# Shorter old weight ring before the down projection, with one eight-product quadruple of the first column pair moved into the middle of the sevens

A Trainium2 kernel in raw Bass, reviewed for correctness before it was run.

## The reference

~~~python
import jax, jax.numpy as jnp
from jax import lax
import numpy as np
D_MODEL = 2048
BATCH = 1
SEQ = 256
DEPTH = 1
CHUNK = 64
EPS = 1e-6
ATTN_HEADS = 16
ATTN_KV_HEADS = 2
ATTN_HEAD_DIM = 64
ATTN_GROUP = ATTN_HEADS // ATTN_KV_HEADS
ATTN_WIDTH = ATTN_HEADS * ATTN_HEAD_DIM
ATTN_KV_WIDTH = ATTN_KV_HEADS * ATTN_HEAD_DIM
WINDOW = 128
WINDOW_CHUNKS = WINDOW // CHUNK
HG_WIDTH = D_MODEL - ATTN_WIDTH
HG_EXPAND = 128
HG_HEADS = HG_WIDTH // HG_EXPAND
HG_KEY_DIM = HG_EXPAND
HG_VAL_DIM = HG_WIDTH // HG_HEADS
HG_KEY_WIDTH = HG_HEADS * HG_KEY_DIM
D_MIX = ATTN_WIDTH + HG_WIDTH
D_FF = 5632
CONV_WIDTH = 3
SPLIT_SIZES = (ATTN_WIDTH, ATTN_KV_WIDTH, ATTN_KV_WIDTH, HG_KEY_WIDTH, HG_KEY_WIDTH, HG_WIDTH, HG_WIDTH)
SPLIT_POINTS = tuple(int(s) for s in np.cumsum(SPLIT_SIZES)[:-1])
D_IN_PROJ = int(sum(SPLIT_SIZES))
kernel_name = "hybrid_swa_hgrn2_convffn"
def rms_norm(x, gain):
    xf = x.astype(jnp.float32)
    y = xf * lax.rsqrt(jnp.mean(xf * xf, axis=-1, keepdims=True) + EPS)
    return (y * gain.astype(jnp.float32)).astype(x.dtype)
def alibi_slopes(n_heads):
    return jnp.asarray(np.array([2.0 ** (-8.0 * (h + 1) / n_heads) for h in range(n_heads)], dtype=np.float32))
def sliding_window_attention(q, k, v, q_gain, k_gain, sinks):
    B, S = q.shape[0], q.shape[1]
    nc = S // CHUNK
    qc = rms_norm(q.reshape(B, nc, CHUNK, ATTN_KV_HEADS, ATTN_GROUP, ATTN_HEAD_DIM), q_gain)
    kc = rms_norm(k.reshape(B, nc, CHUNK, ATTN_KV_HEADS, ATTN_HEAD_DIM), k_gain)
    vc = v.reshape(B, nc, CHUNK, ATTN_KV_HEADS, ATTN_HEAD_DIM)
    def band(t):
        tp = jnp.pad(t, ((0, 0), (WINDOW_CHUNKS - 1, 0), (0, 0), (0, 0), (0, 0)))
        return jnp.concatenate([tp[:, j:j + nc] for j in range(WINDOW_CHUNKS)], axis=2)
    kb, vb = band(kc), band(vc)
    scores = jnp.einsum('bnqhgd,bnkhd->bnhgqk', qc, kb).astype(jnp.float32) * (ATTN_HEAD_DIM ** -0.5)
    chunk_idx = jnp.arange(nc)
    q_pos = chunk_idx[:, None] * CHUNK + jnp.arange(CHUNK)[None, :]
    k_pos = (chunk_idx[:, None] - (WINDOW_CHUNKS - 1)) * CHUNK + jnp.arange(WINDOW)[None, :]
    dist = jnp.abs(q_pos[:, :, None] - k_pos[:, None, :]).astype(jnp.float32)
    valid = k_pos >= 0
    slopes = alibi_slopes(ATTN_HEADS).reshape(ATTN_KV_HEADS, ATTN_GROUP)
    scores = scores - slopes[None, None, :, :, None, None] * dist[None, :, None, None, :, :]
    scores = jnp.where(valid[None, :, None, None, None, :], scores, -1e30)
    sink = jnp.broadcast_to(sinks.astype(jnp.float32).reshape(1, 1, ATTN_KV_HEADS, ATTN_GROUP, 1, 1),
                            scores.shape[:-1] + (1,))
    probs = jax.nn.softmax(jnp.concatenate([scores, sink], axis=-1), axis=-1)[..., :-1]
    out = jnp.einsum('bnhgqk,bnkhd->bnqhgd', probs.astype(vb.dtype), vb)
    return out.reshape(B, S, ATTN_WIDTH)
def hgrn2(q, f, i, g, lower_bound, norm_gain):
    B, S = q.shape[0], q.shape[1]
    nc = S // CHUNK
    out_dtype = q.dtype
    qf = jax.nn.silu(q.astype(jnp.float32))
    forget = lower_bound + (1.0 - lower_bound) * jax.nn.sigmoid(f.astype(jnp.float32))
    kf = 1.0 - forget
    log_f = jnp.log(forget)
    def to_chunks(t, d):
        return t.reshape(B, nc, CHUNK, HG_HEADS, d).transpose(1, 0, 3, 2, 4)
    xs = (to_chunks(qf, HG_KEY_DIM), to_chunks(kf, HG_KEY_DIM),
          to_chunks(log_f, HG_KEY_DIM), to_chunks(i.astype(jnp.float32), HG_VAL_DIM))
    causal = jnp.tril(jnp.ones((CHUNK, CHUNK), dtype=bool))
    def step(state, inp):
        q_c, k_c, lf_c, v_c = inp
        b = jnp.cumsum(lf_c, axis=-2)
        rel = b[..., :, None, :] - b[..., None, :, :]
        decay = jnp.exp(jnp.where(causal[:, :, None], rel, -jnp.inf))
        scores = jnp.einsum('bhtd,bhsd,bhtsd->bhts', q_c, k_c, decay)
        intra = jnp.einsum('bhts,bhsv->bhtv', scores, v_c)
        inter = jnp.einsum('bhtd,bhdv->bhtv', q_c * jnp.exp(b), state)
        b_last = b[..., -1:, :]
        new_state = (jnp.exp(b_last)[..., 0, :, None] * state
                     + jnp.einsum('bhsd,bhsv->bhdv', k_c * jnp.exp(b_last - b), v_c))
        return new_state, intra + inter
    state0 = jnp.zeros((B, HG_HEADS, HG_KEY_DIM, HG_VAL_DIM), jnp.float32)
    _, ys = lax.scan(step, state0, xs)
    o = ys.transpose(1, 0, 3, 2, 4).reshape(B, S, HG_HEADS, HG_VAL_DIM)
    o = rms_norm(o, norm_gain)
    o = o * jax.nn.silu(g.astype(jnp.float32)).reshape(B, S, HG_HEADS, HG_VAL_DIM)
    return o.reshape(B, S, HG_WIDTH).astype(out_dtype)
def conv_ffn(h, w_up, conv_w, conv_b, w_down):
    S = h.shape[1]
    u = h @ w_up
    up = jnp.pad(u, ((0, 0), (CONV_WIDTH - 1, 0), (0, 0)))
    u = sum(conv_w[j] * up[:, j:j + S] for j in range(CONV_WIDTH)) + conv_b
    a, b = jnp.split(u, 2, axis=-1)
    return (jax.nn.silu(a) * b) @ w_down
def setup_inputs(seed: int = 0) -> dict:
    key = jax.random.key(seed)
    ks = jax.random.split(key, 16)
    nrm = jax.random.normal
    return {
        "x": nrm(ks[0], (BATCH, SEQ, D_MODEL), jnp.float32),
        "attn_norm": 1.0 + 0.02 * nrm(ks[1], (DEPTH, D_MODEL), jnp.float32),
        "w_in": nrm(ks[2], (DEPTH, D_MODEL, D_IN_PROJ), jnp.float32) * D_MODEL ** -0.5,
        "q_norm": 1.0 + 0.02 * nrm(ks[3], (DEPTH, ATTN_HEAD_DIM), jnp.float32),
        "k_norm": 1.0 + 0.02 * nrm(ks[4], (DEPTH, ATTN_HEAD_DIM), jnp.float32),
        "attn_sinks": 0.5 * nrm(ks[5], (DEPTH, ATTN_HEADS), jnp.float32),
        "hg_lb_logits": 0.5 * nrm(ks[6], (DEPTH + 1, HG_KEY_WIDTH), jnp.float32),
        "hg_norm": 1.0 + 0.02 * nrm(ks[7], (DEPTH, HG_VAL_DIM), jnp.float32),
        "w_out": nrm(ks[8], (DEPTH, D_MIX, D_MODEL), jnp.float32) * D_MIX ** -0.5,
        "ffn_norm": 1.0 + 0.02 * nrm(ks[9], (DEPTH, D_MODEL), jnp.float32),
        "w_ffn_up": nrm(ks[10], (DEPTH, D_MODEL, 2 * D_FF), jnp.float32) * D_MODEL ** -0.5,
        "ffn_conv_w": nrm(ks[11], (DEPTH, CONV_WIDTH, 2 * D_FF), jnp.float32) * CONV_WIDTH ** -0.5,
        "ffn_conv_b": 0.01 * nrm(ks[12], (DEPTH, 2 * D_FF), jnp.float32),
        "w_ffn_down": nrm(ks[13], (DEPTH, D_FF, D_MODEL), jnp.float32) * D_FF ** -0.5,
    }
def reference(x, attn_norm, w_in, q_norm, k_norm, attn_sinks, hg_lb_logits, hg_norm, w_out,
              ffn_norm, w_ffn_up, ffn_conv_w, ffn_conv_b, w_ffn_down):
    lower_bounds = jnp.cumsum(jax.nn.softmax(hg_lb_logits.astype(jnp.float32), axis=0), axis=0)
    for l in range(DEPTH):
        h = rms_norm(x, attn_norm[l])
        p = h @ w_in[l]
        aq, ak, av, hq, hf, hi, hg = jnp.split(p, SPLIT_POINTS, axis=-1)
        attn_out = sliding_window_attention(aq, ak, av, q_norm[l], k_norm[l], attn_sinks[l])
        hg_out = hgrn2(hq, hf, hi, hg, lower_bounds[l], hg_norm[l])
        mix = jnp.concatenate([attn_out, hg_out], axis=-1)
        x = x + mix @ w_out[l]
        h = rms_norm(x, ffn_norm[l])
        x = x + conv_ffn(h, w_ffn_up[l], ffn_conv_w[l], ffn_conv_b[l], w_ffn_down[l])
    return x
_drawn_inputs = setup_inputs
def setup_inputs(seed=0):
    import zlib
    import numpy as np
    out = dict(_drawn_inputs(seed))
    spreads = {}
    factors = {'attn_norm': 3.967,
     'q_norm': 8.0,
     'k_norm': 8.0,
     'attn_sinks': 8.0,
     'hg_norm': 6.236,
     'ffn_norm': 11.593,
     'ffn_conv_b': 24.499}
    for name, (base, spread) in spreads.items():
        noise = np.random.default_rng([zlib.crc32(name.encode()), seed]).standard_normal(out[name].shape)
        drawn = base * np.exp(spread * noise) if base else spread * noise
        out[name] = __import__('jax').numpy.asarray(drawn.astype(out[name].dtype))
    for name, factor in factors.items():
        out[name] = (out[name] * factor).astype(out[name].dtype)
    return out
~~~

## The kernel before

This version passed the check below.

Parts that the change does not touch are left out, as marked.

~~~python
import concourse.bass as bass
from concourse import mybir
from contextlib import ExitStack
F32 = mybir.dt.float32
F32R = mybir.dt.float32r
I32 = mybir.dt.int32
ACT = mybir.ActivationFunctionType
ALU = mybir.AluOpType
AX = mybir.AxisListType.X
P = 128
D_MODEL, SEQ, CHUNK = 2048, 256, 64
EPS = 1e-6
HEADS, KV_HEADS, HEAD_DIM = 16, 2, 64
HG_HEADS, HG_DIM = 8, 128
D_FF, CONV = 5632, 3
KT = D_MODEL // P
KT_FF = D_FF // P
TT = SEQ // P
RING = 4
HALF_UNIT = 512
FREE = 1
BANK_PAIRS = 2
GC = 256
GT = 512
Q_GROUPS = HEADS * HEAD_DIM // GC
PAIRS = HG_HEADS // 2
COL_Q, COL_KV = 0, HEADS * HEAD_DIM
COL_HQ = COL_KV + 2 * KV_HEADS * HEAD_DIM
COL_HF = COL_HQ + HG_HEADS * HG_DIM
COL_HI = COL_HF + HG_HEADS * HG_DIM
COL_HG = COL_HI + HG_HEADS * HG_DIM
BLOCK = 4
LEVELS = [4, 8, 16, 32, 64]
MASKED_LEVELS = LEVELS[:-1]
NARROW = 32
NL = len(LEVELS)
HALF = P // 2
UP_GROUPS = D_FF // GC
OUT_GROUPS = D_MODEL // GT
COLUMN_TILES = [slice(0, HALF), slice(HALF, P)]
NARROW_TILES = [slice(k, k + NARROW) for k in range(0, P, NARROW)]
CHUNKS = KT // 4
Q_F0 = 1 + Q_GROUPS
QUADS_OUT = KT // 8
Q_OUT = Q_F0 + 4 * PAIRS
Q_UP = Q_OUT + QUADS_OUT * OUT_GROUPS
Q_DOWN = Q_UP + 2 * UP_GROUPS
QUADRUPLES = KT_FF // 2
COLUMN_PAIRS = OUT_GROUPS // 2
PATTERNS = ["CCCCSSSSSSSSSSSSSSSSSc", "CcSSSSSSSDSSSSSSSSSSCc"]
KINDS = "".join(PATTERNS)
SEVENS = PATTERNS[0].count("S")
SEVEN_AT = [[at for at, kind in enumerate(pattern) if kind == "S"] for pattern in PATTERNS]
EIGHT_AT = [[at for at, kind in enumerate(pattern) if kind != "S"] for pattern in PATTERNS]
RESIDENT_SUMS = 14
PARKED_SUMS = SEVENS - RESIDENT_SUMS
LAST_PARKED_TURN = 7
FIRST_PARKED_TURN = LAST_PARKED_TURN - PARKED_SUMS + 1
SEVEN_ORDER = [*range(FIRST_PARKED_TURN), *range(RESIDENT_SUMS, SEVENS), *range(FIRST_PARKED_TURN, RESIDENT_SUMS)]
LAST_SUM_IN_DRAM = [SEVEN_ORDER[turn] for turn in range(SEVENS) if turn % 3]
K_PAIR_AT = [[SEVEN_ORDER[SEVEN_AT[pair].index(at)] if at in SEVEN_AT[pair] else SEVENS + EIGHT_AT[pair].index(at)
              for at in range(QUADRUPLES)] for pair in range(COLUMN_PAIRS)]
ADDED_BEHIND = (23, "a")
MERGE_BEHIND = [(22, "a"), (43, "b")]
OLD_RING = 4
SLOTS = 4
SUM_3_AT, SUM_4_AT = 6, 5
SMALL_SLOT = SLOTS - 1
def slots_in_turn():
    slot_of, turn = [None] * OLD_RING, 0
    for kind in KINDS[OLD_RING:]:
        if kind in "CD":
            slot_of.append(SMALL_SLOT)
        else:
            slot_of.append(turn % SMALL_SLOT)
            turn += 1
    return slot_of
SLOT_OF = slots_in_turn()
HI_SLOTS = 2
SUM_STEP = (8, 3)
FIRST_SUM_UNIT, SUM_PAUSES = 20, [(30, 38), (110, 120)]
SCRATCH = 1024
G_OUT = 0
G_UP = G_OUT + OUT_GROUPS
G_DOWN = G_UP + 2 * UP_GROUPS
KEYS = 2 * P
PENALTIES = 12
FAR = -1e34
ROW = P * 4
EXP_MAX = 2.0 ** 62
FORGET_MIN = 2.0 ** -63
def hybrid_layer(nc, x, attn_norm, w_in, q_norm, k_norm, sinks, lb_logits, hg_norm, w_out,
                 ffn_norm, w_up, conv_w, conv_b, w_down, out):
    ctx = ExitStack()
    with ctx:
        def sb(name, shape, dt=F32):
            return ctx.enter_context(nc.sbuf_tensor(name, shape, dt))
        def sem(name):
            return ctx.enter_context(nc.semaphore(name))
# ... lines 100 to 117 left out
        N_SMALL = 2 * HG_HEADS + 3 + 2 * KT
        N_CONV = 2 * D_FF // P
# ... lines 120 to 133 left out
        X_GAIN = [0, KT]
        LB = 2 * KT
        Q_GAIN = LB + 2 * HG_HEADS
        K_GAIN = Q_GAIN + 1
        HG_GAIN = Q_GAIN + 2
        C_BIAS = N_SMALL
# ... lines 140 to 167 left out
        U = sb_at(place, "U", [P, 2, SEQ + 2])
        C = sb_at(place, "C", [P, 2, 2, SEQ])
# ... lines 170 to 172 left out
        FE = sb_at(place, "FE", [P, 2, SEQ])
        setup_place = list(place)
        QE = sb_at(place, "QE", [P, 2, SEQ])
        GE = sb_at(place, "GE", [P, TT, GC])
        OG = sb_at(place, "OG", [P, TT, 2, P])
        V = sb_at(place, "V", [P, TT, 2 * P])
        SG = sb_at(place, "SG", [P, 2 * SEQ])
        SQ = sb_at(place, "SQ", [P, 2 * SEQ])
        RS = sb_at(place, "RS", [P, 2 * SEQ])
        ST = sb_at(place, "ST", [P, 2, 3, P])
        shared = list(place)
        K = sb_at(place, "K", [P, 2, SEQ])
        LF = sb_at(place, "LF", [P, 2 * SEQ])
        B = sb_at(place, "B", [P, 2 * SEQ])
        XK = sb_at(place, "XK", [P, NL, 2 * SEQ])
        QB = sb_at(place, "QB", [P, 2 * SEQ])
        KB = sb_at(place, "KB", [P, 2 * SEQ])
        twice_centre = sb_at(place, "twice_centre", [P, 2 * SEQ // BLOCK])
        ahead_of_e = list(place)
        E = sb_at(place, "E", [P, NL + 1, 2, 2 * SEQ // 2])
# ... lines 193 to 198 left out
        QN = sb_at(place, "QN", [P, 2, SEQ])
        PR = sb_at(place, "PR", [P, 4, KEYS])
        top = sb_at(place, "top", [P, 4, TT])
        place = list(setup_place)
        PT = sb_at(place, "PT", [P, 2, 2, 2, 2, P])
# ... lines 204 to 218 left out
        PARKED_IN_SMALL = 2 * PARKED_SUMS - 1
# ... lines 220 to 222 left out
        sums_in_dram = nc.dram_tensor("s_parked", (P, PARKED_SUMS * 2 * 3 * P), F32)
# ... lines 224 to 233 left out
        u_sums = nc.dram_tensor("u_sums", (SEVENS * 3 * P, 2 * GT), F32)
        u_sums_v = u_sums.ap().rearrange("(n j p) (c m) -> n j p c m", j=3, p=P, m=GT)
        u_rows = u_sums.ap().rearrange("(n j p) m -> n j p m", j=3, p=P)
        parked = nc.dram_tensor("x2_parked", (SEQ, D_MODEL), F32)
        parked_v = parked.ap().rearrange("(t p) n -> p t n", p=P)
        bank = [ctx.enter_context(nc.psum_tensor(f"bank{i}", [P, 512], F32)) for i in range(8)]
# ... lines 240 to 317 left out
        X_BANKS = 7
# ... lines 319 to 331 left out
        IG_QUADS = [Q_F0 + 4 * j + c for j in range(PAIRS) for c in (2, 3)]
        OF_I, OF_G = slice(0, GC), slice(GC, 2 * GC)
        CROSS, WITHIN = slice(P, 2 * P), 2 * P
# ... lines 335 to 342 left out
        def is_seven(pair, at):
            return PATTERNS[pair][at] == "S"
        def seven_of(pair, at):
            return pair * SEVENS + SEVEN_AT[pair].index(at)
        def last_sum_in_dram(q):
            pair, at = divmod(q, QUADRUPLES)
            return is_seven(pair, at) and K_PAIR_AT[pair][at] in LAST_SUM_IN_DRAM
        def fourth_sums_loaded(q):
            n = sum(last_sum_in_dram(m) and SLOT_OF[m] == SLOT_OF[q] for m in range(OLD_RING, q + 1))
            return 16 * n
        def piece_number(q, piece):
            return Q_DOWN * RING + 2 * q + "ab".index(piece)
        def parts_of(q):
            return "xyz" if is_seven(*divmod(q, QUADRUPLES)) else "ab"
        def part_number(q, part):
            return Q_DOWN * RING + sum(len(parts_of(n)) for n in range(q)) + parts_of(q).index(part)
        def last_part_in(q, piece, same_place, blocks):
            last = []
            for n in range(*blocks(q, piece).indices(7)):
                users = [part_number(m, p) for m in range(OLD_RING, q) if same_place(m) for p in parts_of(m)
                         if n in range(*blocks(m, p).indices(7))]
                if users:
# ... lines 365 to 368 left out
        def hi_part_before(q, piece):
            return last_part_in(q, piece, lambda m: m % HI_SLOTS == q % HI_SLOTS, blocks_of)
        LAST_OLD = part_number(OLD_RING - 1, "b")
        def last_old_in(units):
            return max(n for n in range(LAST_OLD - RING + 1, LAST_OLD + 1) if n % RING in units)
        def blocks_of(q, piece):
            if is_seven(*divmod(q, QUADRUPLES)):
# ... lines 376 to 392 left out
        def hi_slot(q, piece):
            return hi_slots[q % HI_SLOTS][:, blocks_of(q, piece), :]
        def in_large_slot(q):
            return KINDS[q] in "cd"
        def loaded_of(q, piece):
            return (four_loaded if in_large_slot(q) else down_loaded)[piece][SLOT_OF[q]]
        def down_loads(q, piece):
            n = sum(2 if is_seven(*divmod(m, QUADRUPLES)) and piece == "a" else 1 for m in range(OLD_RING, q + 1)
                    if SLOT_OF[m] == SLOT_OF[q] and in_large_slot(m) == in_large_slot(q))
            return 16 * n
        def wait_for_down(engine, q, loads):
# ... lines 404 to 420 left out
        SUMS_BACK_AT = [5, 5]
        X2_BACK_AT = [[14, 16, 18, 20], [13, 15, 17, 19]]
        FIRST_HALF, SECOND_HALF = slice(0, GT // 2), slice(GT // 2, GT)
        def last_half(pair):
            return bank_q5(pair)[:, FIRST_HALF]
        AS_MERGED = [(1, 0), (0, 0), (0, 1), (1, 1)]
        LAST_BANKS = [(b, t) for b in range(2) for t in range(TT)]
# ... lines 428 to 432 left out
        def _(sp):
# ... lines 434 to 477 left out
            with sp.Fori(0, OUT_GROUPS) as n:
                for c in range(QUADS_OUT):
                    for i in range(RING):
                        load_unit(n * QUADS_OUT + Q_OUT + c, i, w_out_v, 8 * c + 2 * i, 2, n * GT, GT)
            with sp.Fori(0, UP_GROUPS) as g:
                load_channels(g * 2 + Q_UP, w_up_v, g * GC)
                load_channels(g * 2 + Q_UP + 1, w_up_v, g * GC + D_FF)
            def fetch_sums(pair):
                if pair == 0:
                    sp.wait_ge(gated_lo, UP_GROUPS)
                    sp.wait_ge(sum_parked, 16 * PARKED_SUMS)
                else:
# ... lines 490 to 495 left out
            def fetch_x2(pair, part):
                if part == 0 and pair == 0:
                    sp.wait_ge(x2_parked, 16 * OUT_GROUPS)
                t, b = X2_PARTS[part]
# ... lines 500 to 509 left out
            def wait_for_slot(q, part):
                before = raw_part_before(q, part)
                if before is not None:
                    wait_until_used(sp, before)
                elif SLOT_OF[q] == 2:
                    wait_until_used(sp, last_old_in({"a": (0, 1), "x": (0, 1), "y": (1, 2), "z": (2,), "b": (2, 3)}[part]))
                elif SLOT_OF[q] == SMALL_SLOT and part == "b":
                    wait_until_used(sp, last_old_in((3,)))
            def load_seven(pair, at):
# ... lines 519 to 531 left out
            def load_four(pair, at):
                q = q_of(pair, at)
                for r, piece in enumerate("ab"):
                    wait_for_slot(q, piece)
                    sp.dma_start(raw_of(q, piece), w_down_v[:, 2 * K_PAIR_AT[pair][at] + r, :, pair, :])\
                        .then_inc(loaded_of(q, piece), 16)
            for q in range(OLD_RING):
                load_old(q)
            wait_until_used(sp, Q_DOWN * RING - 1)
            sp.wait_ge(sums_added, 16 * (2 * SEVENS + len(LAST_SUM_IN_DRAM)))
            for pair in range(COLUMN_PAIRS):
                for at in range(QUADRUPLES):
                    if q_of(pair, at) < OLD_RING:
                        continue
                    if is_seven(pair, at):
# ... lines 547 to 628 left out
        def _(act):
# ... lines 630 to 717 left out
            def copy_halves(quad, n, banks):
                act.wait_ge(units_used, (quad + 2) * RING)
                if n == 0:
                    act.wait_ge(k_normed, 1)
                elif n <= Q_GROUPS:
                    act.wait_ge(w_in_taken, n + 1)
                else:
# ... lines 725 to 779 left out
            def sigmoid_rest(n):
# ... lines 781 to 783 left out
                act.activation(SG[:, :], SG[:, :], ACT.Exp, scale=-1.0).then_inc(sg_made, 1)
            def q_slot(j, quad, attention_ends=False):
                sigmoid_exp(Q_F0 + 2 * j + 1, SG[:, :])
                make_hi(quad + 1, 0)
# ... lines 788 to 825 left out
            def g_slot(j, quad):
                for i in range(RING):
                    make_hi(quad + 1, i)
            def f_slot_of_next(j, quad, last=False):
                act.wait_ge(units_used, (quad + 1) * RING)
                for t in range(TT):
# ... lines 832 to 887 left out
            act.wait_ge(x_summed, 2)
            for t in range(TT):
                inverse_rms(t, TT + t)
            act.preload_act_table_set("silu_and_others")
            make_hi(Q_UP + 1, 2)
            spread_row(1)
            make_hi(Q_UP + 1, 3)
            def last_tap(n, ab, g):
                act.wait_ge(groups_evacuated, n + BANK_PAIRS + G_UP + 1)
                for c in range(2):
                    col = g * 2 + ab * (N_CONV // 2) + c
                    act.activation(C[:, ab, c, :], U[:, c, 2:SEQ + 2], ACT.Identity,
                                   scale=cols[:, bass.ds(col + conv_col(2), 1)],
                                   bias=cols[:, bass.ds(col + C_BIAS, 1)]).then_inc(tap2, 1)
            def a_work(g, quad):
                make_hi(quad, 0)
                act.wait_ge(ab_made, g + FREE)
                last_tap(g * 2, 0, g)
                make_hi(quad, 1)
                act.wait_ge(tap0, g * 4 + 2)
                a = C[:, 0, :, :].rearrange("p c t -> p (c t)")
                act.activation(a, a, ACT.Silu).then_inc(silu_a, 1)
                for i in range(2, RING):
                    make_hi(quad, i)
            def b_work(g, quad):
                make_hi(quad, 0)
                last_tap(g * 2 + 1, 1, g)
                make_hi(quad, 1)
                make_hi(quad, 2)
                act.wait_ge(ab_made, g + 1 + FREE)
                act.copy(gated[:, bass.ds(g * 2, 2), 0:SEQ], C[:, 1, :, :]).then_inc(gated_hi, 1)
                make_hi(quad, 3)
            def hi_of_sums(g):
                blocks = C[:, 1, :, :].rearrange("p c (t m) -> p (c t) m", t=TT)
                if g == 7:
                    act.wait_ge(x2_parked, 16 * OUT_GROUPS)
                if g > RESIDENT_SUMS:
                    act.wait_ge(sum_parked, 16 * (g - RESIDENT_SUMS))
                act.wait_ge(s_made, g + 1)
                act.copy(gated[:, 2 * g, P:2 * P], blocks[:, 0, :])
                act.copy(s_tiles[g][0][:, :, :], blocks[:, 1:4, :]).then_inc(s_rounded, 1)
            def park_sums(g):
                act.wait_ge(s_split, g + 1)
                act.dma_start(sums_in_dram_v[:, g - RESIDENT_SUMS, :, :], at_the_end.bitcast(F32))\
                    .then_inc(sum_parked, 16)
            for g in range(SEVENS + 1):
                a_work(g, g * 2 + Q_UP + 2)
                if g > RESIDENT_SUMS:
                    park_sums(g - 1)
                b_work(g, g * 2 + Q_UP + 3)
                if g < SEVENS:
                    hi_of_sums(g)
            with act.Fori(SEVENS + 1, UP_GROUPS - 1) as g:
                a_work(g, g * 2 + Q_UP + 2)
                b_work(g, g * 2 + Q_UP + 3)
            a_work(UP_GROUPS - 1, Q_DOWN)
            act.wait_ge(sum_parked, 16 * PARKED_SUMS)
            b_work(UP_GROUPS - 1, Q_DOWN + 1)
            def hi_of(pair, at):
                q = q_of(pair, at)
                for part in parts_of(q):
                    if part == "z":
                        act.wait_ge(sums_of_block_made, seven_of(pair, at) + 1)
                        if last_sum_in_dram(q):
                            act.wait_ge(fourth_loaded[SLOT_OF[q]], fourth_sums_loaded(q))
                    else:
                        wait_for_down(act, q, {"x": "a", "y": "b"}.get(part, part))
                    if q == OLD_RING:
                        of_raw = last_old_in({"x": (0, 1), "y": (1, 2), "z": (2, 3)}[part])
                        act.wait_ge(units_split, of_raw + 1 + RING)
                    elif q == OLD_RING + 1:
                        if part == "x":
                            act.wait_ge(units_split, last_old_in((3,)) + 1 + RING)
                        wait_until_used(act, last_old_in({"x": (0,), "y": (1,), "z": (2,)}[part]))
                    else:
                        wait_until_used(act, hi_part_before(q, part))
                    copied = act.copy(hi_slot(q, part), raw_of(q, part))
                    if part != "y":
                        copied.then_inc(units_hi, 1)
                    if (q, part) in MERGE_BEHIND:
                        copy_partial(MERGE_BEHIND.index((q, part)))
            def copy_partial(pair):
                wait_until_used(act, part_number(q_of(pair, SEVEN_AT[pair][-1]), "z"))
                act.copy(partial, bank_p1(pair)[:, :]).then_inc(partial_copied, 1)
            for pair in range(COLUMN_PAIRS):
                for at in range(QUADRUPLES):
                    if q_of(pair, at) >= OLD_RING:
                        hi_of(pair, at)
                    if pair == 1 and at == 1:
                        act.wait_ge(out_added, 4)
                        for t in range(TT):
                            act.dma_start(out_pair_v[:, t, :, 0, :],
                                          x2[:, t, :].rearrange("p (b m) -> p b m", b=2)).then_inc(stored, 16)
            for n, (b, t) in enumerate(LAST_BANKS[:-1]):
                act.wait_ge(out_added, 4 + n + 1)
# ... lines 983 to 990 left out
        def _(dve):
            def make_lo(quad, i):
                dve.wait_ge(units_hi, quad * RING + i + 1)
                dve.tensor_tensor(w_lo[:, i, :], raw[:, i, :], w_hi[:, i, :].bitcast(F32), ALU.subtract)\
                    .then_inc(units_split, 1)
            def evacuate(group, n, units, dst):
                dve.wait_ge(units_used, units + RING)
                b0, b1 = pair_of(group)
                dve.tensor_reduce(dst[:, 0, :], b0[:, :].rearrange("p (h t) -> p t h", h=2), AX, ALU.add)
# ... lines 1000 to 1217 left out
            def scale_q(l):
# ... lines 1219 to 1221 left out
                return dve.tensor_tensor(e, q_right, e, ALU.mult)
            def q_slot(j, quad, attention_ends=False):
                clamp(j * 3)
                make_lo(quad + 1, 0)
# ... lines 1226 to 1310 left out
            def g_slot(j, quad):
# ... lines 1312 to 1316 left out
                make_lo(quad + 1, 3)
            def f_slot_of_next(j, quad, last=False):
                clamp(j * 3 + 2)
                make_lo(quad + 1, 0)
# ... lines 1321 to 1348 left out
            hg_mix_lo(PAIRS - 1)
            def add_to_x(group, units, n):
                dve.wait_ge(units_used, units + RING)
                c = bass.ds(n * GT, GT)
                for t in range(TT):
# ... lines 1354 to 1369 left out
            dve.memset(U[:, :, 0:2], 0.0).then_inc(u_cleared, 1)
            make_lo(Q_UP + 1, 0)
            second_norm(OUT_GROUPS - 1)
            dve.wait_ge(x_squared, 2 * TT + TT * OUT_GROUPS)
            dve.tensor_reduce(ss[:, :], ss_part[:, :, :], AX, ALU.add).then_inc(x_summed, 1)
            for i in range(1, RING):
                make_lo(Q_UP + 1, i)
            dve.wait_ge(row_made, 2)
            def taps(n, ab, g, quad):
                dst = U[:, :, 2:SEQ + 2]
                evacuate(G_UP + ab, n, (n + Q_UP + 1) * RING, dst)
                make_lo(quad, 0)
                for tap, before, after in ((1, tap2, tap1), (0, tap1, tap0)):
                    for c in range(2):
                        col = g * 2 + ab * (N_CONV // 2) + c + conv_col(tap)
                        dve.wait_ge(before, n * 2 + c + 1)
                        dve.scalar_tensor_tensor(C[:, ab, c, :], U[:, c, tap:tap + SEQ],
                                                 cols[:, bass.ds(col, 1)], C[:, ab, c, :],
                                                 ALU.mult, ALU.add).then_inc(after, 1)
                make_lo(quad, 1)
            def a_work(g, quad):
                taps(g * 2, 0, g, quad)
                for i in range(2, RING):
                    make_lo(quad, i)
            def b_work(g, quad, sums_too=False):
                taps(g * 2 + 1, 1, g, quad)
                dve.wait_ge(silu_a, g + 1)
                dve.wait_ge(tap0, g * 4 + 4)
                a = C[:, 0, :, :].rearrange("p c t -> p (c t)")
                b = C[:, 1, :, :].rearrange("p c t -> p (c t)")
                dve.tensor_tensor(b, a, b, ALU.mult).then_inc(ab_made, 1)
                make_lo(quad, 2)
                dve.wait_ge(gated_hi, g + 1)
                dve.tensor_tensor(gated[:, bass.ds(g * 2, 2), SEQ:2 * SEQ], C[:, 1, :, :],
                                  gated[:, bass.ds(g * 2, 2), 0:SEQ].bitcast(F32), ALU.subtract)\
                    .then_inc(gated_lo, 1)
                if sums_too:
                    sums_of_activations(g)
                make_lo(quad, 3)
            def sums_of_activations(g):
                blocks = C[:, 1, :, :].rearrange("p c (t m) -> p (c t) m", t=TT)
                a11, a21, a12, a22 = [blocks[:, n, :] for n in range(4)]
                dve.wait_ge(gated_lo, g + 1)
                dve.tensor_tensor(a22, a21, a22, ALU.subtract).then_inc(summed_step, 1)
                dve.wait_ge(summed_step, 3 * g + 1)
                dve.tensor_tensor(a21, a11, a21, ALU.subtract).then_inc(summed_step, 1)
                dve.wait_ge(summed_step, 3 * g + 2)
                dve.tensor_tensor(a11, a22, a11, ALU.subtract).then_inc(summed_step, 1)
                dve.wait_ge(summed_step, 3 * g + 3)
                dve.tensor_tensor(a12, a11, a12, ALU.add).then_inc(s_made, 1)
            def lo_of_sums(g):
                blocks = C[:, 1, :, :].rearrange("p c (t m) -> p (c t) m", t=TT)
                dve.wait_ge(s_rounded, g + 1)
                dve.tensor_tensor(gated[:, 2 * g, SEQ + P:2 * SEQ], blocks[:, 0, :],
                                  gated[:, 2 * g, P:2 * P].bitcast(F32), ALU.subtract)
                dve.tensor_tensor(s_tiles[g][1][:, :, :], blocks[:, 1:4, :],
                                  s_tiles[g][0][:, :, :].bitcast(F32), ALU.subtract).then_inc(s_split, 1)
            for g in range(SEVENS):
                a_work(g, g * 2 + Q_UP + 2)
                b_work(g, g * 2 + Q_UP + 3, sums_too=True)
                lo_of_sums(g)
            with dve.Fori(SEVENS, UP_GROUPS - 1) as g:
                a_work(g, g * 2 + Q_UP + 2)
                b_work(g, g * 2 + Q_UP + 3)
            a_work(UP_GROUPS - 1, Q_DOWN)
            b_work(UP_GROUPS - 1, Q_DOWN + 1)
            c0, c1 = slice(0, GT), slice(GT, 2 * GT)
            def free_the_banks(pair):
                wait_until_used(dve, part_number(q_of(pair, SEVEN_AT[pair][-1]), "z"))
                dve.wait_ge(x2_back, 16 * 4 * (pair + 1))
                dve.tensor_tensor(x2[:, 0, c0], x2[:, 0, c0], bank_q5(pair)[:, :], ALU.add)
                dve.tensor_tensor(x2[:, 1, c0], x2[:, 1, c0], bank_q5(pair)[:, :], ALU.add).then_inc(banks_merged, 1)
                dve.wait_ge(partial_copied, pair + 1)
                dve.tensor_tensor(x2[:, 0, c1], x2[:, 0, c1], bank_p1(pair)[:, :], ALU.add).then_inc(banks_merged, 1)
                dve.tensor_tensor(partial, partial, bank_p6(pair)[:, :], ALU.add).then_inc(banks_merged, 1)
                dve.wait_ge(banks_merged, 4 * pair + 3)
                dve.tensor_tensor(partial_of_p7, partial, bank_p7(pair)[:, :], ALU.add).then_inc(banks_merged, 1)
            def rest_of_merge(pair):
                dve.wait_ge(banks_merged, 4 * pair + 4)
                dve.tensor_tensor(x2[:, 0, c0], x2[:, 0, c0], partial, ALU.subtract)
                dve.tensor_tensor(x2[:, 1, c1], x2[:, 1, c1], partial_of_p7, ALU.add)
                dve.tensor_tensor(x2[:, 1, c0], x2[:, 1, c0], partial_of_p7, ALU.subtract).then_inc(merged, 1)
            def split(q, piece):
                dve.wait_ge(units_hi, piece_number(q, piece) + 1)
                dve.tensor_tensor(lo_slot(q, piece), raw_of(q, piece), hi_slot(q, piece).bitcast(F32),
                                  ALU.subtract).then_inc(units_split, 1)
            def sums_of_weights(pair, at):
                q = q_of(pair, at)
                raw_blocks = slots[SLOT_OF[q]][0]
                b22, b12, sum_2, sum_3, sum_4 = [raw_blocks[:, m, :] for m in (1, 2, 4, SUM_3_AT, SUM_4_AT)]
# ... lines 1460 to 1462 left out
                if before is not None:
                    wait_until_used(dve, before)
                elif SLOT_OF[q] == 2:
                    wait_until_used(dve, last_old_in((2, 3)))
                if not last_sum_in_dram(q):
# ... lines 1468 to 1490 left out
            for pair in range(COLUMN_PAIRS):
                for at in range(QUADRUPLES):
                    if q_of(pair, at) >= OLD_RING:
                        lo_of(pair, at)
                    for merging in range(COLUMN_PAIRS):
# ... lines 1496 to 1503 left out
        def _(pe):
# ... lines 1505 to 1509 left out
            def turn_x(n, t):
# ... lines 1511 to 1513 left out
                if t == TT - 1:
                    last.then_inc(x_transposed, 1)
                elif n == 0:
                    last.then_inc(front_turned, 1)
            def second_norm(n):
# ... lines 1519 to 1526 left out
            def high(i, banks, first, final):
                for k in range(4):
                    for b in range(2):
                        c = slice(k * GC + b * P, k * GC + (b + 1) * P)
                        m = pe.matmul(banks[b][:, :], w_hi[:, i, c], hs[:, 4 * i + k, :],
                                      start=(first and k == 0), stop=(final and k == 3))
                return m
            def low(i, banks):
                for k in range(4):
                    for b in range(2):
                        c = slice(k * GC + b * P, k * GC + (b + 1) * P)
                        m = pe.matmul(banks[b][:, 0:SEQ], w_lo[:, i, c], hs[:, 4 * i + k, 0:SEQ],
                                      start=False, stop=False)
                return m
            def unit_channels(quad, i, banks, in_the_middle=None):
                pe.wait_ge(units_split, quad * RING + i + 1 + RING)
                if i % 2 == 0:
                    high(i, banks, i == 0, False)
                    last = low(i, banks)
                else:
                    low(i, banks)
                    if in_the_middle is not None:
                        in_the_middle()
                    last = high(i, banks, False, i == RING - 1)
                last.then_inc(units_used, 1)
            def quad_channels(quad, banks):
                for i in (0, 1):
                    pe.wait_ge(units_split, quad * RING + i + 1 + RING)
                    high(i, banks, i == 0, False)
                for i in (0, 1):
                    low(i, banks).then_inc(units_used, 1)
# ... lines 1558 to 1560 left out
                for i in (2, 3):
                    high(i, banks, False, i == RING - 1).then_inc(units_used, 1)
            def unit_tokens(quad, i, group, src, k0, k_all):
                pe.wait_ge(units_split, quad * RING + i + 1 + RING)
                banks = pair_of(group)
                for t in range(TT):
                    for k in range(2):
                        hi, lo = w_hi[:, i, k * GT:(k + 1) * GT], w_lo[:, i, k * GT:(k + 1) * GT]
                        x_hi = src[:, k0 + k, t * P:(t + 1) * P]
                        x_lo = src[:, k0 + k, SEQ + t * P:SEQ + (t + 1) * P]
                        pe.matmul(banks[t][:, :], x_hi, hi, start=(k0 + k == 0), stop=False)
                        pe.matmul(banks[t][:, :], x_hi, lo, start=False, stop=False)
                        last = pe.matmul(banks[t][:, :], x_lo, hi, start=False, stop=(k0 + k == k_all - 1))
                last.then_inc(units_used, 1)
            pe.wait_ge(all_mean_made, 1)
# ... lines 1576 to 1588 left out
            HIGH, LOW = slice(0, SEQ), slice(SEQ, 2 * SEQ)
            def first_products(i, tiles, weights, x_part, last_of_all=False):
                for k in tiles:
                    tile = RING * i + k
                    for b in range(2):
                        at = k * GC + b * P
                        last = pe.matmul(bank[0][:, b * SEQ:(b + 1) * SEQ], weights[:, i, at:at + P],
                                         hs[:, tile, x_part],
                                         start=(tile == 0 and b == 0 and weights is w_hi and x_part is HIGH),
                                         stop=(last_of_all and tile == KT - 1), skip_group_check=True)
                return last
            def first_of_all():
# ... lines 1601 to 1735 left out
            def unit_i_and_g(quad, i, j, u):
                pe.wait_ge(units_split, quad * RING + i + 1 + RING)
                for t in range(TT):
                    for k in range(2):
# ... lines 1740 to 1742 left out
                        o = bank_ig[j][t][:, :]
                        pe.matmul(o, x_hi, hi, start=(u == 0 and k == 0), stop=False)
                        pe.matmul(o, x_hi, lo, start=False, stop=False)
                        last = pe.matmul(o, x_lo, hi, start=False, stop=(2 * u + k == KT - 1))
                last.then_inc(units_used, 1)
            def q_slot(j, quad):
# ... lines 1749 to 1800 left out
            def output(j):
                pe.wait_ge(st_made, j * 2 + 2 + FREE)
                pe.wait_ge(v_made, j + 1)
                for h in range(2):
                    v = slice(h * P, (h + 1) * P)
                    o = [bank_o[:, (t * 2 + h) * P:(t * 2 + h + 1) * P] for t in range(TT)]
                    pe.matmul(o[0], ST[:, h, 0, :], V[:, 0, v], start=True, stop=True)
                    pe.matmul(o[1], ST[:, h, 2, :], V[:, 0, v], start=True, stop=False)
                    last = pe.matmul(o[1], ST[:, h, 1, :], V[:, 1, v], start=False, stop=True)
                last.then_inc(o_made, 1)
            def turn_output(j):
# ... lines 1812 to 1841 left out
            for n in range(OUT_GROUPS):
                pe.wait_ge(groups_evacuated, G_OUT + n + 1)
                for u in range(KT // 2):
                    if n == 0 and 2 * u >= KT // 2:
                        pe.wait_ge(hg_lo, u - KT // 4 + 1)
                    unit_tokens(Q_OUT + n * QUADS_OUT + u // RING, u % RING, G_OUT + n, mix, 2 * u, KT)
                    if n == 0 and u == 1:
                        output(PAIRS - 1)
                    if n == 0 and u == 3:
                        turn_output(PAIRS - 1)
                    if n and u == 1:
                        second_norm(n - 1)
            def turn_last():
# ... lines 1855 to 1860 left out
            for i in range(RING):
                unit_channels(Q_UP + 1, i, pair_of(G_UP + 1))
                if i == 0:
                    spread_rms(1)
            with pe.Fori(1, UP_GROUPS) as g:
                for ab in range(2):
                    pe.wait_ge(groups_evacuated, g * 2 + ab + G_UP + 1)
                    quad_channels(g * 2 + ab + Q_UP, pair_of(G_UP + ab))
            def three(dst, x_hi, x_lo, hi, lo, start, stop):
                pe.matmul(dst[:, :], x_hi, hi, start=start, stop=False)
                pe.matmul(dst[:, :], x_hi, lo, start=False, stop=False)
                return pe.matmul(dst[:, :], x_lo, hi, start=False, stop=stop)
            def of_gated(tile, t):
                return (gated[:, tile, t * P:(t + 1) * P], gated[:, tile, SEQ + t * P:SEQ + (t + 1) * P])
            def hi_and_lo(q, piece, m):
                if q < OLD_RING:
                    i, c = piece_number(q, piece) % RING, slice(m * GT, (m + 1) * GT)
                    return w_hi[:, i, c], w_lo[:, i, c]
                return hi_slot(q, piece)[:, m, :], lo_slot(q, piece)[:, m, :]
            def of_slot(q, m):
                return hi_slots[q % HI_SLOTS][:, m, :], slots[SLOT_OF[q]][1][:, m, :]
            def four(pair, at):
                q = q_of(pair, at)
                for r, piece in enumerate("ab"):
                    pe.wait_ge(units_split, piece_number(q, piece) + 1 + RING)
                    for n, (b, t) in enumerate(AS_MERGED if pair == 1 and at == 0 and r == 0 else LAST_BANKS):
                        if pair == 1 and at == 0 and r == 0:
                            pe.wait_ge(banks_merged, n + 1)
                        last = three(bank_c(pair, t, b), *of_gated(2 * K_PAIR_AT[pair][at] + r, t),
                                     *hi_and_lo(q, piece, b),
                                     at == 0 and r == 0, at == QUADRUPLES - 1 and r == 1)
                        if at == QUADRUPLES - 1 and r == 1 and (b, t) != LAST_BANKS[-1]:
                            last.then_inc(bank_done, 1)
                    last.then_inc(units_used, 1)
            def last_by_banks(pair):
                at = QUADRUPLES - 1
                q = q_of(pair, at)
                def add(n, r, c=slice(0, GT), dst=None, start=False):
                    b, t = LAST_BANKS[n]
                    piece = "ab"[r]
# ... lines 1901 to 1933 left out
            for pair in range(COLUMN_PAIRS):
                for at in range(QUADRUPLES):
# ... lines 1936 to 1938 left out
                    if pair == 0 and at == QUADRUPLES - 1:
                        pe.wait_ge(gated_lo, UP_GROUPS)
                    if pair == 1 and at == SEVEN_AT[1][0]:
                        pe.wait_ge(out_added, 4)
# ... lines 1943 to 1948 left out
_INS = ["x", "attn_norm", "w_in", "q_norm", "k_norm", "attn_sinks", "hg_lb_logits", "hg_norm", "w_out",
        "ffn_norm", "w_ffn_up", "ffn_conv_w", "ffn_conv_b", "w_ffn_down"]
_LAYER = {"w_in", "w_out", "w_ffn_up", "ffn_conv_w", "w_ffn_down"}
def kernel(**inputs):
# ... lines 1953 to 1958 left out
    for name in _INS:
# ... lines 1960 to 1963 left out
        args.append(nc.dram_tensor(f"in_{name}_dram", a.shape, _mybir.dt.from_np(a.dtype),
                                   kind="ExternalInput").ap())
    out = nc.dram_tensor("out_dram", (SEQ, D_MODEL), _mybir.dt.float32, kind="ExternalOutput").ap()
# ... lines 1967 to 1970 left out
~~~

## The change

The down projection starts with a few quadruples that still run through the unit ring of the up projection, then switches to the slot scheme in which most quadruples take seven products instead of eight. The change ends the ring one quadruple earlier, after six units rather than eight. The displaced eight-product quadruple becomes a `D` among the sevens of column pair 0, as column pair 1 already has it. The last up group then converts only two units of the second down quad, and the first-use waits of the two hi slots are chosen by slot parity, since the first slotted quadruple is now odd.

~~~diff
--- before.py
+++ after.py
@@ -46,9 +46,9 @@
 Q_UP = Q_OUT + QUADS_OUT * OUT_GROUPS
 Q_DOWN = Q_UP + 2 * UP_GROUPS
 QUADRUPLES = KT_FF // 2
 COLUMN_PAIRS = OUT_GROUPS // 2
-PATTERNS = ["CCCCSSSSSSSSSSSSSSSSSc", "CcSSSSSSSDSSSSSSSSSSCc"]
+PATTERNS = ["CCCSSSSSSSSDSSSSSSSSSc", "CcSSSSSSSDSSSSSSSSSSCc"]
 KINDS = "".join(PATTERNS)
 SEVENS = PATTERNS[0].count("S")
 SEVEN_AT = [[at for at, kind in enumerate(pattern) if kind == "S"] for pattern in PATTERNS]
 EIGHT_AT = [[at for at, kind in enumerate(pattern) if kind != "S"] for pattern in PATTERNS]
@@ -61,9 +61,9 @@
 K_PAIR_AT = [[SEVEN_ORDER[SEVEN_AT[pair].index(at)] if at in SEVEN_AT[pair] else SEVENS + EIGHT_AT[pair].index(at)
               for at in range(QUADRUPLES)] for pair in range(COLUMN_PAIRS)]
 ADDED_BEHIND = (23, "a")
 MERGE_BEHIND = [(22, "a"), (43, "b")]
-OLD_RING = 4
+OLD_RING = 3
 SLOTS = 4
 SUM_3_AT, SUM_4_AT = 6, 5
 SMALL_SLOT = SLOTS - 1
 def slots_in_turn():
@@ -908,16 +908,18 @@
                 a = C[:, 0, :, :].rearrange("p c t -> p (c t)")
                 act.activation(a, a, ACT.Silu).then_inc(silu_a, 1)
                 for i in range(2, RING):
                     make_hi(quad, i)
-            def b_work(g, quad):
+            def b_work(g, quad, units=RING):
                 make_hi(quad, 0)
                 last_tap(g * 2 + 1, 1, g)
                 make_hi(quad, 1)
-                make_hi(quad, 2)
+                if units > 2:
+                    make_hi(quad, 2)
                 act.wait_ge(ab_made, g + 1 + FREE)
                 act.copy(gated[:, bass.ds(g * 2, 2), 0:SEQ], C[:, 1, :, :]).then_inc(gated_hi, 1)
-                make_hi(quad, 3)
+                if units > 3:
+                    make_hi(quad, 3)
             def hi_of_sums(g):
                 blocks = C[:, 1, :, :].rearrange("p c (t m) -> p (c t) m", t=TT)
                 if g == 7:
                     act.wait_ge(x2_parked, 16 * OUT_GROUPS)
@@ -941,9 +943,9 @@
                 a_work(g, g * 2 + Q_UP + 2)
                 b_work(g, g * 2 + Q_UP + 3)
             a_work(UP_GROUPS - 1, Q_DOWN)
             act.wait_ge(sum_parked, 16 * PARKED_SUMS)
-            b_work(UP_GROUPS - 1, Q_DOWN + 1)
+            b_work(UP_GROUPS - 1, Q_DOWN + 1, units=2 * OLD_RING - RING)
             def hi_of(pair, at):
                 q = q_of(pair, at)
                 for part in parts_of(q):
                     if part == "z":
@@ -951,12 +953,13 @@
                         if last_sum_in_dram(q):
                             act.wait_ge(fourth_loaded[SLOT_OF[q]], fourth_sums_loaded(q))
                     else:
                         wait_for_down(act, q, {"x": "a", "y": "b"}.get(part, part))
-                    if q == OLD_RING:
+                    first_use = q < OLD_RING + HI_SLOTS
+                    if first_use and q % HI_SLOTS == 0:
                         of_raw = last_old_in({"x": (0, 1), "y": (1, 2), "z": (2, 3)}[part])
                         act.wait_ge(units_split, of_raw + 1 + RING)
-                    elif q == OLD_RING + 1:
+                    elif first_use:
                         if part == "x":
                             act.wait_ge(units_split, last_old_in((3,)) + 1 + RING)
                         wait_until_used(act, last_old_in({"x": (0,), "y": (1,), "z": (2,)}[part]))
                     else:
@@ -1390,23 +1393,25 @@
             def a_work(g, quad):
                 taps(g * 2, 0, g, quad)
                 for i in range(2, RING):
                     make_lo(quad, i)
-            def b_work(g, quad, sums_too=False):
+            def b_work(g, quad, sums_too=False, units=RING):
                 taps(g * 2 + 1, 1, g, quad)
                 dve.wait_ge(silu_a, g + 1)
                 dve.wait_ge(tap0, g * 4 + 4)
                 a = C[:, 0, :, :].rearrange("p c t -> p (c t)")
                 b = C[:, 1, :, :].rearrange("p c t -> p (c t)")
                 dve.tensor_tensor(b, a, b, ALU.mult).then_inc(ab_made, 1)
-                make_lo(quad, 2)
+                if units > 2:
+                    make_lo(quad, 2)
                 dve.wait_ge(gated_hi, g + 1)
                 dve.tensor_tensor(gated[:, bass.ds(g * 2, 2), SEQ:2 * SEQ], C[:, 1, :, :],
                                   gated[:, bass.ds(g * 2, 2), 0:SEQ].bitcast(F32), ALU.subtract)\
                     .then_inc(gated_lo, 1)
                 if sums_too:
                     sums_of_activations(g)
-                make_lo(quad, 3)
+                if units > 3:
+                    make_lo(quad, 3)
             def sums_of_activations(g):
                 blocks = C[:, 1, :, :].rearrange("p c (t m) -> p (c t) m", t=TT)
                 a11, a21, a12, a22 = [blocks[:, n, :] for n in range(4)]
                 dve.wait_ge(gated_lo, g + 1)
@@ -1431,9 +1436,9 @@
             with dve.Fori(SEVENS, UP_GROUPS - 1) as g:
                 a_work(g, g * 2 + Q_UP + 2)
                 b_work(g, g * 2 + Q_UP + 3)
             a_work(UP_GROUPS - 1, Q_DOWN)
-            b_work(UP_GROUPS - 1, Q_DOWN + 1)
+            b_work(UP_GROUPS - 1, Q_DOWN + 1, units=2 * OLD_RING - RING)
             c0, c1 = slice(0, GT), slice(GT, 2 * GT)
             def free_the_banks(pair):
                 wait_until_used(dve, part_number(q_of(pair, SEVEN_AT[pair][-1]), "z"))
                 dve.wait_ge(x2_back, 16 * 4 * (pair + 1))
~~~

## The check

The check is the build for the chip, then a run in the instruction-level simulator with its race detector on. The run must end, and the outputs must be finite and agree with the reference within bounds. The ways it can end:

A. it passes
B. a data race: two accesses to the same memory (SBUF, PSUM or DRAM) that nothing orders, a PSUM bank conflict among them
C. a semaphore race: a wait that different increments can meet, or an increment or clear that is not ordered with a wait and can change what the wait sees
D. deadlock or hang: instructions wait on each other for ever, whether the build finds the cycle, the simulator stops, or the run times out
E. NaN or inf turns up in an output or on the way
F. wrong values: finite, but they differ from the reference by more than the check allows
G. a read of memory that was never written or still holds another tile's data, or an access out of bounds
H. the build refuses the kernel: no space, an operand or instruction that the hardware rules do not allow, or a check of the builder such as low-precision accumulation
I. the chip stops the program with an error

## The review, before the run

**Pattern arithmetic.** The new row is 3 C, 8 S, D, 9 S, c, which makes 22 entries with 17 S. `SEVENS`, `SEVEN_ORDER`, `LAST_SUM_IN_DRAM` and the `sums_added` target stay as they were. `EIGHT_AT[0]` becomes [0, 1, 2, 11, 21], so the eights still cover K pairs 17 to 21 once each. Tiles 40 and 41 are now multiplied at position 11. They are never overwritten by the in-place sums (`gated[:, 2 * g, P:2 * P]`), which touch only g < 17.

**Unit counts.** The old quadruples use units +0 to +5 past `Q_DOWN * RING`. `a_work(UP_GROUPS - 1, Q_DOWN)` converts four. `b_work` with `units=2 * OLD_RING - RING` = 2 converts units 0 and 1 on both ACT and DVE. The two unit guards match on each engine, and `taps` already holds `make_lo(quad, 0)` and `make_lo(quad, 1)`. `units_hi` therefore stands at +6, and `split` for q=3 waits for `piece_number` + 1 = +7, which ACT's part x supplies. A seven raises `units_hi` twice (x and z), matching `2 * q`.

**`last_old_in` with a half turn.** `LAST_OLD` is +5 and the range is +2 to +5, so units 2, 3, 0, 1 map to +2, +3, +4, +5. Taking the maximum is right across the wrap.

**Hi slots.** The waits imply that slot 0 lies on `raw`, and that slot 1 lies on the end of raw unit 3 and w_hi units 0 to 2. q=3 is odd and takes the second branch.
- Part x waits for the split of +3 and the use of +4.
- Part y waits for the use of +5; part z for +2.

q=4 is even and waits for the splits of +5, +5 and +3. Keeping the old `q == OLD_RING` test would have swapped these. From q=5 on, `hi_part_before` finds the last earlier use of the part's blocks in the same hi slot, which is at q-2 where q-2 is a seven.

**Slots.** The large turns are unchanged: turn 0 is now q=3, turn 8 is q=12 and turn 17 is q=21. Slot 2 is first used at q=5, with waits +5, +5, +2 on SP and +3 on DVE. The last parked turn, 7, moves from position 11 to 10. Turn 10 stays at 14, so `X2_BACK_AT[0]` keeps its relation to the sevens. `SUMS_BACK_AT` 5 still precedes parked turn 5, now at position 8.

**Small slot.** q=11 is now its first user. Part b waits for `last_old_in((3,))` = +3; part a has no wait of its own. By then SP has passed `gated_lo` = 22 at position 5. q=22 now finds q=11 through `raw_part_before`. `down_loads` gives 16, 32, 48, 64 for q = 11, 22, 31, 42, and each reload waits for the use of the previous one. No two loads therefore fill one count together, the danger described in the Trainium skill's "DMA: Bandwidth & Descriptors".

**Parked sums beside D.** If they shared the small slot, D's early load would overwrite them. In pair 1 the passing version already loads D at 9 while the parked sums fetched at 5 are still needed at turn 7, position 10. The regions should therefore be disjoint. This is inferred, because the layout lines are not shown.

**PSUM.** `four` starts the banks only at `at == 0` and ends at position 21, so D accumulates. PE cannot begin sevens before DVE has passed `b_work(21)`, hence the last up banks are evacuated.

**Deadlock.** ACT waits at q=3 for PE's +4 and +5. These need only `make_lo` of units 0 and 1, which precede it. SP's `gated_lo` wait at position 5 does not depend on later loads. `MERGE_BEHIND` names q=22 and q=43, both unmoved, and `SEVEN_AT[0][-1]` is still 20.

**Least trust.** The first use of the small slot at q=11 instead of q=22, above all part a and its lo half, whose place in SBUF is not visible.

A 77%, B 10%, C 1%, D 4%, E 1%, F 3%, G 2%, H 1%, I 1%.
Forecast: A.

## The result

The version passed the check. It also gave the right result on a Trainium2 chip.

## An earlier try

An earlier version of this change deadlocked:

~~~text
DeadlockException: Deadlock detected!
simulate(): machine quiescent with 43 timeline(s) still parked — deadlock:
  core 0 I-2864: parked on SemWait { wait: SyncWait { sync_type: semaphore, id: 102, ant_name: Some("loaded2"), wait_mode: sem_ge_imm, wait_value: Some(1328), wait_reg: None }, receive_overhead_ns: 4 }
  core 0 I-5471: parked on SemWait { wait: SyncWait { sync_type: semaphore, id: 104, ant_name: Some("units_hi"), wait_mode: sem_ge_imm, wait_value: Some(299), wait_reg: None }, receive_overhead_ns: 7 }
  core 0 I-5473: parked on DeviceAcquire { device: Engine { engine: DVE, component: WAIT_STAGE }, role: OTHER, parts: DeviceParts { mask: 65535, mode: 0 } }
  core 0 I-5475: parked on DeviceAcquire { device: Engine { engine: DVE, component: WAIT_STAGE }, role: OTHER, parts: DeviceParts { mask: 65535, mode: 0 } }
  core 0 I-5477: parked on DeviceAcquire { device: Engine { engine: DVE, component: WAIT_STAGE }, role: OTHER, parts: DeviceParts { mask: 65535, mode: 0 } }
  core 0 I-623: parked on SemWait { wait: SyncWait { sync_type: semaphore, id: 208, ant_name: Some("gated_lo"), wait_mode: sem_ge_imm, wait_value: Some(22), wait_reg: None }, receive_overhead_ns: 0 }
[cut]
~~~

From that version to this one:

~~~diff
--- before.py
+++ after.py
@@ -903,26 +903,28 @@
                 make_hi(quad, 0)
                 act.wait_ge(ab_made, g + FREE)
                 last_tap(g * 2, 0, g)
                 make_hi(quad, 1)
                 act.wait_ge(tap0, g * 4 + 2)
                 a = C[:, 0, :, :].rearrange("p c t -> p (c t)")
                 act.activation(a, a, ACT.Silu).then_inc(silu_a, 1)
                 for i in range(2, RING):
                     make_hi(quad, i)
-            def b_work(g, quad):
+            def b_work(g, quad, units=RING):
                 make_hi(quad, 0)
                 last_tap(g * 2 + 1, 1, g)
                 make_hi(quad, 1)
-                make_hi(quad, 2)
+                if units > 2:
+                    make_hi(quad, 2)
                 act.wait_ge(ab_made, g + 1 + FREE)
                 act.copy(gated[:, bass.ds(g * 2, 2), 0:SEQ], C[:, 1, :, :]).then_inc(gated_hi, 1)
-                make_hi(quad, 3)
+                if units > 3:
+                    make_hi(quad, 3)
             def hi_of_sums(g):
                 blocks = C[:, 1, :, :].rearrange("p c (t m) -> p (c t) m", t=TT)
                 if g == 7:
                     act.wait_ge(x2_parked, 16 * OUT_GROUPS)
                 if g > RESIDENT_SUMS:
                     act.wait_ge(sum_parked, 16 * (g - RESIDENT_SUMS))
                 act.wait_ge(s_made, g + 1)
                 act.copy(gated[:, 2 * g, P:2 * P], blocks[:, 0, :])
                 act.copy(s_tiles[g][0][:, :, :], blocks[:, 1:4, :]).then_inc(s_rounded, 1)
@@ -936,32 +938,33 @@
                     park_sums(g - 1)
                 b_work(g, g * 2 + Q_UP + 3)
                 if g < SEVENS:
                     hi_of_sums(g)
             with act.Fori(SEVENS + 1, UP_GROUPS - 1) as g:
                 a_work(g, g * 2 + Q_UP + 2)
                 b_work(g, g * 2 + Q_UP + 3)
             a_work(UP_GROUPS - 1, Q_DOWN)
             act.wait_ge(sum_parked, 16 * PARKED_SUMS)
-            b_work(UP_GROUPS - 1, Q_DOWN + 1)
+            b_work(UP_GROUPS - 1, Q_DOWN + 1, units=2 * OLD_RING - RING)
             def hi_of(pair, at):
                 q = q_of(pair, at)
                 for part in parts_of(q):
                     if part == "z":
                         act.wait_ge(sums_of_block_made, seven_of(pair, at) + 1)
                         if last_sum_in_dram(q):
                             act.wait_ge(fourth_loaded[SLOT_OF[q]], fourth_sums_loaded(q))
                     else:
                         wait_for_down(act, q, {"x": "a", "y": "b"}.get(part, part))
-                    if q == OLD_RING:
+                    first_use = q < OLD_RING + HI_SLOTS
+                    if first_use and q % HI_SLOTS == 0:
                         of_raw = last_old_in({"x": (0, 1), "y": (1, 2), "z": (2, 3)}[part])
                         act.wait_ge(units_split, of_raw + 1 + RING)
-                    elif q == OLD_RING + 1:
+                    elif first_use:
                         if part == "x":
                             act.wait_ge(units_split, last_old_in((3,)) + 1 + RING)
                         wait_until_used(act, last_old_in({"x": (0,), "y": (1,), "z": (2,)}[part]))
                     else:
                         wait_until_used(act, hi_part_before(q, part))
                     copied = act.copy(hi_slot(q, part), raw_of(q, part))
                     if part != "y":
                         copied.then_inc(units_hi, 1)
                     if (q, part) in MERGE_BEHIND:
@@ -1385,33 +1388,35 @@
                         dve.wait_ge(before, n * 2 + c + 1)
                         dve.scalar_tensor_tensor(C[:, ab, c, :], U[:, c, tap:tap + SEQ],
                                                  cols[:, bass.ds(col, 1)], C[:, ab, c, :],
                                                  ALU.mult, ALU.add).then_inc(after, 1)
                 make_lo(quad, 1)
             def a_work(g, quad):
                 taps(g * 2, 0, g, quad)
                 for i in range(2, RING):
                     make_lo(quad, i)
-            def b_work(g, quad, sums_too=False):
+            def b_work(g, quad, sums_too=False, units=RING):
                 taps(g * 2 + 1, 1, g, quad)
                 dve.wait_ge(silu_a, g + 1)
                 dve.wait_ge(tap0, g * 4 + 4)
                 a = C[:, 0, :, :].rearrange("p c t -> p (c t)")
                 b = C[:, 1, :, :].rearrange("p c t -> p (c t)")
                 dve.tensor_tensor(b, a, b, ALU.mult).then_inc(ab_made, 1)
-                make_lo(quad, 2)
+                if units > 2:
+                    make_lo(quad, 2)
                 dve.wait_ge(gated_hi, g + 1)
                 dve.tensor_tensor(gated[:, bass.ds(g * 2, 2), SEQ:2 * SEQ], C[:, 1, :, :],
                                   gated[:, bass.ds(g * 2, 2), 0:SEQ].bitcast(F32), ALU.subtract)\
                     .then_inc(gated_lo, 1)
                 if sums_too:
                     sums_of_activations(g)
-                make_lo(quad, 3)
+                if units > 3:
+                    make_lo(quad, 3)
             def sums_of_activations(g):
                 blocks = C[:, 1, :, :].rearrange("p c (t m) -> p (c t) m", t=TT)
                 a11, a21, a12, a22 = [blocks[:, n, :] for n in range(4)]
                 dve.wait_ge(gated_lo, g + 1)
                 dve.tensor_tensor(a22, a21, a22, ALU.subtract).then_inc(summed_step, 1)
                 dve.wait_ge(summed_step, 3 * g + 1)
                 dve.tensor_tensor(a21, a11, a21, ALU.subtract).then_inc(summed_step, 1)
                 dve.wait_ge(summed_step, 3 * g + 2)
                 dve.tensor_tensor(a11, a22, a11, ALU.subtract).then_inc(summed_step, 1)
@@ -1426,19 +1431,19 @@
                                   s_tiles[g][0][:, :, :].bitcast(F32), ALU.subtract).then_inc(s_split, 1)
             for g in range(SEVENS):
                 a_work(g, g * 2 + Q_UP + 2)
                 b_work(g, g * 2 + Q_UP + 3, sums_too=True)
                 lo_of_sums(g)
             with dve.Fori(SEVENS, UP_GROUPS - 1) as g:
                 a_work(g, g * 2 + Q_UP + 2)
                 b_work(g, g * 2 + Q_UP + 3)
             a_work(UP_GROUPS - 1, Q_DOWN)
-            b_work(UP_GROUPS - 1, Q_DOWN + 1)
+            b_work(UP_GROUPS - 1, Q_DOWN + 1, units=2 * OLD_RING - RING)
             c0, c1 = slice(0, GT), slice(GT, 2 * GT)
             def free_the_banks(pair):
                 wait_until_used(dve, part_number(q_of(pair, SEVEN_AT[pair][-1]), "z"))
                 dve.wait_ge(x2_back, 16 * 4 * (pair + 1))
                 dve.tensor_tensor(x2[:, 0, c0], x2[:, 0, c0], bank_q5(pair)[:, :], ALU.add)
                 dve.tensor_tensor(x2[:, 1, c0], x2[:, 1, c0], bank_q5(pair)[:, :], ALU.add).then_inc(banks_merged, 1)
                 dve.wait_ge(partial_copied, pair + 1)
                 dve.tensor_tensor(x2[:, 0, c1], x2[:, 0, c1], bank_p1(pair)[:, :], ALU.add).then_inc(banks_merged, 1)
                 dve.tensor_tensor(partial, partial, bank_p6(pair)[:, :], ALU.add).then_inc(banks_merged, 1)
~~~

## Which parts matter

Each of these was run through the same check:

- the change without its part at lines 65 to 912 (from `OLD_RING = 4`) of the kernel before: was refused by the build ("ValueError: substring not found /   line 1972, in kernel: hybrid_layer(nc, *args, out) /   line 371, in hybrid_layer: LAST_OLD = part_number(OLD_RING - 1, "b")")
- the change without its part at lines 916 to 945 (from `make_hi(quad, 2)`) of the kernel before: deadlocked ("DeadlockException: Deadlock detected! / simulate(): machine quiescent with 41 timeline(s) still parked — deadlock: /   core 0 I-2864: parked on SemWait { wait: SyncWait { sync_type: semaphore, id: 102, ant_name: Some("loaded2"), wait_mode: sem_ge_imm, wait_value: Some(1328), wait_reg: None }, receive_overhead_ns: 4 }")

## Why

**Unit counts.** `Q_UP` is 29 and `Q_DOWN` is 73, so the first ring unit of the down projection is 292. With `OLD_RING = 3` the old quadruples own units 292 to 297: four in quad 73 and two in quad 74. `a_work(UP_GROUPS - 1, Q_DOWN)` converts the four, and `b_work(..., units=2 * OLD_RING - RING)` converts the two, on ACT and on DVE.

**What the earlier try shows.** It shortened the ring but kept four conversions in the last `b_work`. It stopped with a wait on `loaded2` at 1328, one on `units_hi` at 299 and one on `gated_lo` at 22.

In code order, SP calls `load_old` under `for q in range(OLD_RING)`, now only for q = 0, 1, 2. ACT's last `b_work` still reached `make_hi(quad, 2)` for unit 298. Nothing visible loads that unit any more, since `load_old(3)` is no longer called. DVE's `make_lo(74, 2)` waits for 74 * 4 + 2 + 1 = 299, the printed value.

Both blocked steps stand before the last `gated_hi` and `gated_lo` increments in their engines' code. The 22nd `gated_lo` therefore never came. The root is a consumer whose producer was removed; the other waits pile up behind it.

**What the run without the ACT part shows.** With lines 916 to 945 left out, DVE was trimmed and ACT was not. The same instruction, I-2864, parked on the same `loaded2` value. ACT's trim is therefore necessary even with DVE's in place.

Trimming ACT but not DVE was not run. It would be a bad slip: `make_lo(74, 2)` would wait for 299, which part x of q = 3 can supply, although that part is not unit 298.

**Pattern and ring belong together.** With the new pattern and `OLD_RING` still 4, the build stopped at `LAST_OLD = part_number(OLD_RING - 1, "b")`. Position 3 is now `S`, whose parts are "xyz", so "b" is not found.

**Counts after the ring.** After unit 297 `units_hi` is 298. `split` for part a of q = 3 waits for 292 + 6 + 1 = 299, and ACT's part x raises it. A seven raises `units_hi` for x and z only, which agrees with `2 * q` in `piece_number`.

**First use of the hi slots.** q = 3 uses hi slot 1 and q = 4 uses hi slot 0. The new test `first_use and q % HI_SLOTS == 0` picks the waits by slot.

`last_old_in` searches 294 to 297, that is ring units 2, 3, 0, 1. Part x of q = 3 waits for the split of 295 and the use of 296, y for the use of 297, and z for the use of 294.

The old test `q == OLD_RING` would have given q = 3 only split waits and no wait for PE's reads. That would allow an overwrite if slot 1 lies on `w_hi`, as the waits suggest. This was not run by itself: the earlier try had the old test but stalled before reaching it.

**Small slot and banks.** The small slot is first used at q = 11 and again at 22, 31 and 42; `raw_part_before` guards the reuse. Part a of q = 11 has no wait of its own there. The passing run with the race detector reported no race there, but does not show which line supplies the order. For PSUM, unit 296 is split after the last `evacuate` in DVE order, so PE reaches q = 2 only with the up banks read out.

**Not settled.** No run isolates the parity test, DVE's trim or the small slot's first use. The log does not name the engine that waits for `gated_lo`; SP and PE both have such a wait.

## On a chip

The chip run gave the right result, but one chip run shows one set of timings. The Trainium skill's "DMA: Bandwidth & Descriptors" says that only the full semaphore count of a DMA means that all its data has landed, and that two DMAs in flight on one semaphore can fill each other's count. Where the small slot lies is not visible in the printed lines, so they do not show which wait orders part a of the first load into it, and no other chip timing is shown.

## The review in hindsight

The forecast was right. The step that decided it is "The two unit guards match on each engine", followed by `units_hi` at +6 and `split` for q=3 waiting for +7. The runs bear it out: with the guards missing on both engines, or on ACT alone, the kernel deadlocked, and the earlier try's `units_hi` wait stood at 299, which is +7.

The parity step is also sound: "Keeping the old `q == OLD_RING` test would have swapped these". No run tested it alone.

There is one real gap. The unit count compares ACT with DVE and both with the new unit total, but never with the loads SP issues. The visible loop `for q in range(OLD_RING): load_old(q)` is the reason units 2 and 3 of the last quad must not be converted, and the earlier try failed on that load semaphore. The deadlock paragraph checks PE's +4 and +5 and SP's `gated_lo`, but does not follow the ring's loads.

The least trust went to the first use of the small slot, which caused no trouble in the shown runs. The last conversions, where both deadlocks arose, deserved at least as much.

## What to carry to other kernels

When a ring or a stage is shortened, count the loads, the conversions on each engine and the uses against the same new end; a consumer left over from the old length can wait for a load that nobody issues, or take a later increment for its own. Look above all at code shared with full-length trips, such as a last trip called with the default number of units. In a deadlock report, turn each wait value back into a unit number and ask first whether any instruction still produces it. Change tables of kinds and the constants that index them together: here the build refused the pattern without the new ring length.
